# A change to a kernel

A Trainium2 kernel in raw Bass. Each change is traced through the code before it is run; then its result is given, and at the end why.

## The inputs

From the reference program:

~~~python
D_MODEL = 1024
BATCH = 1
SEQ = 512
DEPTH = 2
GRID_W = 64
CTX_LEN = 256
N_MIXERS = 2
CHUNK_A = 128
D_A = 2 * D_MODEL
GROUPS_A = 8
RET_HEADS = 4
RET_DK = D_MODEL // RET_HEADS
RET_DV = 2 * RET_DK
RET_CHUNK = 128
QK_W = RET_HEADS * RET_DK
V_W = RET_HEADS * RET_DV
B_IN_W = 2 * QK_W + 3 * V_W
ROPE_BASE = 10000.0
D_FF = 4 * D_MODEL
LN_EPS = 1e-5
DN_ALPHA = (2 * DEPTH) ** 0.25
DN_BETA = (8 * DEPTH) ** -0.25
N_A_LAYERS = (DEPTH + 1) // 2
N_B_LAYERS = DEPTH // 2
kernel_name = 'hybrid_gmlp_retention_deepnorm_dit'
_drawn_inputs = setup_inputs
def setup_inputs(seed: int = 0) -> dict:
    key = jax.random.key(seed)
    ks = jax.random.split(key, 26)
    f32 = jnp.float32
    def nrm(k, shape, scale=1.0):
        return jax.random.normal(k, shape, f32) * scale
    h_idx = jnp.arange(RET_HEADS, dtype=f32)
    decay_base = -(5.0 + h_idx) * jnp.log(2.0)
    return {
        'x': nrm(ks[0], (BATCH, SEQ, D_MODEL)),
        'c': nrm(ks[1], (BATCH, D_MODEL)),
        'ctx': nrm(ks[2], (BATCH, CTX_LEN, D_MODEL)),
        'c_ctx': nrm(ks[3], (D_MODEL,)),
        'ada_w': nrm(ks[4], (DEPTH, D_MODEL, 6 * D_MODEL), D_MODEL ** -0.5),
        'ada_b': nrm(ks[5], (DEPTH, 6 * D_MODEL), 0.02),
        'ln1_g': 1.0 + nrm(ks[6], (DEPTH, D_MODEL), 0.02),
        'ln1_b': nrm(ks[7], (DEPTH, D_MODEL), 0.02),
        'ln2_g': 1.0 + nrm(ks[8], (DEPTH, D_MODEL), 0.02),
        'ln2_b': nrm(ks[9], (DEPTH, D_MODEL), 0.02),
        'ffn_w1': nrm(ks[10], (DEPTH, D_MODEL, D_FF), D_MODEL ** -0.5),
        'ffn_w2': nrm(ks[11], (DEPTH, D_FF, D_MODEL), D_FF ** -0.5 * DN_BETA),
        'a_w_in': nrm(ks[12], (N_A_LAYERS, D_MODEL, 2 * D_A), D_MODEL ** -0.5),
        'a_b_in': nrm(ks[13], (N_A_LAYERS, 2 * D_A), 0.02),
        'a_ln_g': 1.0 + nrm(ks[14], (N_A_LAYERS, D_A), 0.02),
        'a_ln_b': nrm(ks[15], (N_A_LAYERS, D_A), 0.02),
        'a_w_s': nrm(ks[16], (N_A_LAYERS, GROUPS_A, CHUNK_A, CHUNK_A), CHUNK_A ** -0.5),
        'a_b_s': 1.0 + nrm(ks[17], (N_A_LAYERS, GROUPS_A, CHUNK_A), 0.02),
        'a_w_out': nrm(ks[18], (N_A_LAYERS, D_A, D_MODEL), D_A ** -0.5 * DN_BETA),
        'b_w_in': nrm(ks[19], (N_B_LAYERS, D_MODEL, B_IN_W), D_MODEL ** -0.5),
        'b_decay': jnp.broadcast_to(decay_base, (N_B_LAYERS, 2, RET_HEADS)) + nrm(ks[20], (N_B_LAYERS, 2, RET_HEADS), 0.05),
        'b_w_out': nrm(ks[21], (N_B_LAYERS, V_W, D_MODEL), V_W ** -0.5 * DN_BETA),
    }
def setup_inputs(seed=0):
    import zlib
    import numpy as np
    out = dict(_drawn_inputs(seed))
    spreads = {}
    factors = {'a_b_in': 8.0, 'a_ln_g': 8.0, 'a_ln_b': 8.0, 'a_b_s': 8.0}
    for name, (base, spread) in spreads.items():
        noise = np.random.default_rng([zlib.crc32(name.encode()), seed]).standard_normal(out[name].shape)
        drawn = base * np.exp(spread * noise) if base else spread * noise
        out[name] = jnp.asarray(drawn.astype(out[name].dtype))
    for name, factor in factors.items():
        out[name] = (out[name] * factor).astype(out[name].dtype)
    return out
~~~

## The kernel

This version passes the check below. Parts that the changes do not touch are left out, as marked.

~~~python
import math
from contextlib import ExitStack
import concourse.bass as bass
from concourse import mybir
F32 = mybir.dt.float32
F32R = mybir.dt.float32r
ACT = mybir.ActivationFunctionType
ALU = mybir.AluOpType
P = 128
D = 1024
KC = D // P
LAT, CTX = 4, 2
# ... lines 13 to 20 left out
CH = 4
PIECES_A = 2048 // 512
PIECES_F = 4096 // 512
UNIT = 1024
RAW, SPL = 4, 2
# ... lines 26 to 59 left out
def _mod(group, units, rows=None):
    return [(f"rows{group}", rows, "A") if n == KC - 1 else (f"mod{group}.{n}", None, None) for n in units]
# ... lines 62 to 83 left out
for _x in range(len(CHUNKS)):
    _V0 += _mod(_x, range(KC), 6) + [(f"cols{_x}", 7, "D")]
    if _x in (2, 4, 5):
        _V0 += [(f"unit{[2, 4, 5].index(_x)}", None, None)]
# ... lines 88 to 108 left out
PHASES = [
    ("v0", 1, _V0, dict(units=4, stage=2 * KC, full=2 * KC)),
    ("v", 2, _V, dict(units=4)),
    ("vz", 1, _VZ, dict(units=4)),
    ("rowsum", 1, [("rs0", 4, "A"), ("rs1", 5, "A")], {}),
    ("gmlpa", 1, _GMLP + _DOWN0, dict(units=8, stage=2 * CH, full=2 * CH, add=2 * TILES0)),
    ("gmlp", PIECES_A - 2, _GMLP + _DOWN0M,
     dict(units=8, stage=2 * CH, full=2 * CH, add=2 * TILES0)),
    ("gmlpz", 1, _GMLP + _blocks(LN_ORDER["ln0a"], 4, HALF1["gmlpz"], TILES0 - 1, "ln0a"),
     dict(units=8, stage=2 * CH, full=2 * CH, add=2 * TILES0)),
    ("ln0a", 1, _ln("ln0a"), dict(stage=2 * KC)),
    ("ffn0a", 1, [(x[0], 5, "A") if x[0] == "up1.0" else x for x in _UPS] + _DOWN0, dict(units=8, stage=2 * CH, full=2 * CH, add=2 * TILES0)),
    ("ffn0", PIECES_F - 2, _UPS + _DOWN0M, dict(units=8, stage=2 * CH, full=2 * CH, add=2 * TILES0,
                                                         mods=1)),
    ("ffn0z", 1, _UPS + _blocks(LN_ORDER["ln0b"], 4, HALF1["ffn0z"], TILES0 - 1, "ln0b"),
     dict(units=8, stage=2 * CH, full=2 * CH, add=2 * TILES0, mods=1)),
    ("ln0b", 1, _ln("ln0b"), dict(stage=2 * KC)),
    ("heads", HEADS - 1, _HEAD + _down(LAT, 16), dict(units=20, stage=18, full=16, add=2 * LAT)),
    ("headz", 1, _HEAD + _blocks(LN_ORDER["ln1a"], 16, HALF1["headz"], 1, "ln1a"),
     dict(units=20, stage=18, full=16, add=2 * LAT)),
    ("ln1a", 1, _ln("ln1a"), dict(stage=2 * KC)),
    ("ffn1a", 1, _FFN1 + _down(LAT, 4), dict(units=8, stage=CH, full=CH, add=2 * LAT)),
    ("ffn1", PIECES_F - 2, _STRASSEN, dict(units=8, splits=CH + NPROD, stage=NPROD)),
    ("ffn1z", 1, _FFN1 + [(f"down{h}.{t}", t + LAT * h, "D") for t in range(LAT) for h in range(2)]
     + [(f"down2.{LAT - 1}", 4, "D")],
     dict(units=8, stage=CH, full=CH)),
# ... lines 135 to 141 left out
PER = {}
for _n, _t, _s, _k in PHASES:
    PER[_n] = dict(step=len(_s), A=sum(s[2] == "A" for s in _s), D=sum(s[2] == "D" for s in _s), units=0, mods=0,
                   stage=0, full=0, add=0)
    PER[_n].update(_k)
    PER[_n].setdefault("splits", PER[_n]["units"])
BASE = {}
_sum = dict.fromkeys(PER["v"], 0)
for _n in ORDER:
    BASE[_n] = dict(_sum)
# ... lines 152 to 154 left out
def count(kind, phase, i, j):
    return i * PER[phase][kind] + (BASE[phase][kind] + j + 1)
def before(kind, phase, i=0):
    return i * PER[phase][kind] + BASE[phase][kind]
def step_of(phase, i, label):
    return count("step", phase, i, [s[0] for s in STEPS[phase]].index(label))
# ... lines 161 to 163 left out
def drained(phase, i, label):
    steps = STEPS[phase]
    at = [s[0] for s in steps].index(label)
    who = steps[at][2]
    mine = [s[0] for s in steps if s[2] == who]
    for order in OTHER_ORDER.get(phase, ()):
        if label in order:
            first = min(mine.index(x) for x in order)
            return who, count(who, phase, i, first + order.index(label))
    return who, count(who, phase, i, mine.index(label))
def implied(phase, label):
    if phase.startswith("ffn0") and label in ("up0.0", "up0.1") or phase == "ffn1" and label in ("up2.0", "up3.0"):
        return False
    return phase.startswith("ffn") and label.startswith("up") or phase in ("heads", "headz") and label in ("q0", "q1", "k0", "k1")
def occupants(phase, i, label):
    steps = STEPS[phase]
    at = [s[0] for s in steps].index(label)
# ... lines 181 to 185 left out
    if not (isinstance(i, int) and i == 0) and not implied(phase, label):
        same = [s for s in steps if s[1] == bank][-1]
        who, value = drained(phase, i, same[0])
        found.append((who, value - PER[phase][who]))
        if isinstance(i, int):
            return found
    for p in reversed(ORDER[:ORDER.index(phase)]):
# ... lines 193 to 197 left out
def build(nc, w_units, mod0_units, mod1_units, xT_d, x_d, ctx_d, cols_d, cvec_d, wsT_d, bs_d, bv_d, ln_d, decay_d, dist_d, rope_d,
          small_d, out_d):
    keep = ExitStack()
    with keep:
        def sem(name):
            return keep.enter_context(nc.semaphore(name))
        def sb(name, shape, dt=F32, scope=keep):
            return scope.enter_context(nc.sbuf_tensor(name, shape, dt))
        hT_hi = sb("hT_hi", [P, KC, TOK0], F32R)
        hT_lo = sb("hT_lo", [P, KC, TOK0], F32R)
        raw = sb("raw", [P, RAW, UNIT])
# ... lines 209 to 289 left out
        scr = sb("scr", [P, TILES0, TOKL], scope=in_heads)
        gs = sb("gs", [P, LAT, DV], scope=in_heads)
        y = sb("y", [P, LAT, DV], scope=in_heads)
        dec = sb("dec", [P, 2, 768], scope=in_heads)
        rope = sb("rope", [P, 2, TOKL], scope=in_heads)
        in_heads.close()
        lnbc1 = sb("lnbc1", [P, 2, D], scope=layer1)
        in_v1 = [sb(f"in_v1_{x}", [P, UNIT], F32R, layer1) for x in ("hi", "lo")]
        ln_st1 = sb("ln_st1", [P, 6, 2 * P], scope=layer1)
        sb("pad2", [P, 512], scope=layer1)
        xw1_hi = sb("xw1_hi", [P, 3, UNIT], F32R, layer1)
        xw1_lo = sb("xw1_lo", [P, 3, UNIT], F32R, layer1)
        in_scr = [sb(f"in_scr_{x}", [P, UNIT], F32R, layer1) for x in ("hi", "lo")]
        acc = sb("acc", [P, 5, 2, 512], scope=layer1)
        sraw = sb("sraw", [P, 4, 512], scope=layer1)
        layer1.close()
        at_sums = ExitStack()
        sb("pad5", [P, 2 * PW + 2 * D + 2 * UNIT], scope=at_sums)
        wsum = sb("wsum", [P, 4, UNIT], scope=at_sums)
        at_sums.close()
        bank = [keep.enter_context(nc.psum_tensor(f"bank{b}", [P, 512], F32)) for b in range(8)]
        w_in = [sem(f"w_in{s}") for s in range(RAW)]
        unit0_in = sem("unit0_in")
        unit0_hi = sem("unit0_hi")
        unit0_lo = sem("unit0_lo")
        h0_full = sem("h0_full")
# ... lines 316 to 323 stand in the diff
        combined = sem("combined")
        fold_mul = sem("fold_mul")
        folded = [sem(f"folded{t}") for t in range(LAT)]
        const_in = sem("const_in")
        cvec_in = sem("cvec_in")
        rope_in = sem("rope_in")
        xT_in = [sem(f"xT_in{x}") for x in range(len(CHUNKS))]
        mode_in = [[sem(f"mode_in{x}_{g}") for g in range(len(MOD_LOADS[x]))] for x in range(EIGHTHS)]
        modq_in = [sem(f"modq_in{s}") for s in range(2 * SLOTS_M0)]
        sel_ready = sem("sel_ready")
        res_in = sem("res_in")
        bv_in = sem("bv_in")
        lnbc_in = sem("lnbc_in")
        dec_in = sem("dec_in")
        out_done = sem("out_done")
        hi_done = sem("hi_done")
        lo_done = sem("lo_done")
        pe_step = sem("pe_step")
        act_drain = sem("act_drain")
        dve_drain = sem("dve_drain")
        stage_full = sem("stage_full")
        stage_hi = sem("stage_hi")
        stage_lo = sem("stage_lo")
        sc_zero = sem("sc_zero")
        sc_ready = sem("sc_ready")
        col_ready = sem("col_ready")
# ... lines 350 to 392 left out
        def unit_in(phase, i, k):
            u = BASE[phase]["units"] + k
            value = 16 * (u // RAW + 1) + i * (16 * PER[phase]["units"] // RAW)
            if u % RAW == 1:
                value -= 16 * (i if phase == "ffn1" else PIECES_F - 2 if phase == "ffn1z" else 0)
            return u % RAW, value
        xw0 = [(xw0_hi[:, n, :], xw0_lo[:, n, :]) for n in range(3)]
        xw1 = [(xw1_hi[:, n, :], xw1_lo[:, n, :]) for n in range(3)]
        XW = {"gmlpz": {5 + n: xw0[n] for n in range(3)}, "ffn0z": {5 + n: xw0[n] for n in range(3)},
              "headz": {17 + n: xw1[n] for n in range(3)},
              "ffn1z": {0: [x[:, :] for x in in_scr], 1: (w_hi[:, 1, :], w_lo[:, 1, :]), 2: (w_hi[:, 0, :], w_lo[:, 0, :]),
                        3: [x[:, :] for x in in_v1], 4: [x[:, :] for x in in_scr], 5: xw1[0], 6: xw1[1], 7: xw1[2]},
              "ffn0a": {1: [x[:, :] for x in in_macc], 2: [x[:, :] for x in in_mod1]},
              "heads": {1: [x[:, :] for x in in_mod1], 2: [x[:, :] for x in in_macc]},
              "ffn1a": {1: [x[:, :] for x in in_v1], 2: [x[:, :] for x in in_scr], 3: xw1[1]}}
        LAST = ("gmlpz", "ffn0z", "headz", "ffn1z")
        EARLY_UNITS = (2, 3), (4,), (5,), (6, 7)
        GATED = (4,), (5,), (6, 7), ()
        def halves_of(phase, k, i=0):
            if phase == "ffn1":
                return block_slots[(3, 0, 1, 2)[k % 4]]
            if isinstance(i, int) and i == 0 and k in XW.get(phase, ()):
                return XW[phase][k]
            s = (BASE[phase]["units"] + k + sum(ORDER.index(z) < ORDER.index(phase) for z in LAST)) % SPL
            return w_hi[:, s, :], w_lo[:, s, :]
        block_slots = [(w_hi[:, 1, :], w_lo[:, 1, :]), (w_hi[:, 0, :], w_lo[:, 0, :]), [x[:, :] for x in in_v1],
                       [x[:, :] for x in in_scr]]
        BLOCK_END = [f"up{c}.0" for c in range(CH)] + [f"q{q}.1" for q, _, _ in PRODUCTS]
        B11, B12, B22, B21 = range(4)
        T3, T1, T2, T4 = range(4)
        S3, S1, S2, S4 = range(4)
# ... lines 424 to 431 stand in the diff
        a12, a22 = gy[:, :, 0:256], gy[:, :, 256:512]
        s_of = [two(sraw[:, x, :]) for x in range(4)]
        OPERANDS = [a11, s_of[S3], a12, a22, s_of[S1], s_of[S2], s_of[S4]]
        def operand_halves(n):
            if n < 4:
                return two(pa_hi[:, n * 512:(n + 1) * 512]), two(pa_lo[:, n * 512:(n + 1) * 512])
            at = slice(2 * (n - 4), 2 * (n - 4) + 2)
            return hT_hi[:, at, TOKL:TOK0], hT_lo[:, at, TOKL:TOK0]
        def block_used(p, n):
            if n >= CH:
                return step_of("ffn1", p, BLOCK_END[n - 4])
            if p:
                return step_of("ffn1", p - 1, ("q5.1", "q6.1", "q3.1", "q4.1")[n])
            return step_of("ffn1a", 0, UNIT_END["ffn1a"][(2, 6, 7, 1)[n]])
        def ln_stage(phase, m, w):
            if m < 2:
                return stage[:, m, 0:w]
            if phase == "ln1a":
                return ln_st1[:, m - 2, 0:w]
            return ln_st0[:, m - 2, 0:w]
        def mod_done(phase, i, g, n):
            return step_of(phase, i, f"rows{g}" if n == KC - 1 else f"mod{g}.{n}")
        BASE_RES = {"start": 0, "ln0a": TILES0, "ln0b": 2 * TILES0, "ln1a": 2 * TILES0 + LAT,
                    "ln1b": 2 * TILES0 + 2 * LAT}
        BASE_STAT = {"v": 0, "ln0a": TILES0, "ln0b": 2 * TILES0, "heads": 3 * TILES0,
                     "ln1a": 3 * TILES0 + 8 * HEADS, "ln1b": 3 * TILES0 + 8 * HEADS + LAT}
# ... lines 458 to 499 left out
        def _(sp):
            def weights(u, i=0, per=0):
                if u >= RAW:
                    sp.wait_ge(lo_done, i * per + (u - RAW + 1))
                sp.dma_start(raw[:, u % RAW, :], w_units[i * per + u]).then_inc(w_in[u % RAW], 16)
# ... lines 505 to 542 left out
            sp.dma_start(raw[:, 0, 0:512], w_units[0, :, 0:512]).then_inc(unit0_in, 16)
            load_xT(0)
            for x in range(1, EIGHTHS):
                load_eighth(sp, x, 0)
                load_eighth(sp, x, 1)
                if x == 1:
                    sp.dma_start(raw[:, 0, 512:UNIT], w_units[0, :, 512:UNIT]).then_inc(w_in[0], 16)
# ... lines 550 to 573 left out
            at = BASE["gmlpa"]["units"]
# ... lines 575 to 591 left out
            at = BASE["ffn0a"]["units"]
# ... lines 593 to 602 left out
            def piece(p, units):
                for k in range(8):
                    weights(at + k, p, 8)
                    for n in units.get(k, ()):
# ... lines 607 to 615 left out
            with nc.sync.Fori(0, PIECES_F - 2) as i:
                piece(i, {1: (0, 1), 2: (2, 3), 3: (4, 5), 4: (6, 7)})
            sp.wait_ge(res_base, BASE_RES["ln0a"] + TILES0)
            load_lnbc(lnbc0, 2)
            piece(PIECES_F - 2, {0: (0, 1, 2), 1: (3, 4), 2: (5, 6), 3: (7,)})
            sp.wait_ge(dve_drain, drained("ffn0z", 0, "cols0")[1])
            sp.dma_start(rope[:, :, :], rope_d).then_inc(rope_in, 16)
            store_gate(2, 1, 2, 1)
            store_gate(3, 1, 5, 1)
            sp.wait_ge(rows_out, 96)
            sp.wait_ge(dve_drain, drained("ffn0z", 0, f"down1.{LAT - 1}")[1])
            load_gate(2, 1)
            def weights_from(first, n):
                with nc.sync.Fori(0, n // RAW) as i:
                    for k in range(RAW):
                        weights(first + k, i, RAW)
                for k in range(n // RAW * RAW, n):
                    weights(first + k)
            at = BASE["ffn1a"]["units"] + 2
            weights_from(BASE["heads"]["units"] + RAW, at - BASE["heads"]["units"] - RAW)
            weights(at)
            weights(at + 1)
            sp.wait_ge(pe_step, step_of("headz", 0, "ob0"))
            load_lnbc(lnbc1, 4)
            sp.wait_ge(dve_drain, drained("headz", 0, "down1.0")[1])
            load_gate(3, 1)
            for u in range(at + 2, at + 10):
# ... lines 643 to 655 stand in the diff
                    sp.wait_ge(res_base, BASE_RES["ln1a"] + LAT)
                    load_lnbc(lnbc1, 6)
                for x in range(4):
# ... lines 659 to 672 stand in the diff
                sp.wait_ge(lo_done, before("splits", "ffn1z") + k + 1)
                load(BASE["ffn1z"]["units"] + CH + k, k)
            def store(t, c):
                sp.dma_start(out_d[t * P:(t + 1) * P, c], res_lat[:, t, c]).then_inc(out_done, 16)
            for t in range(2):
                sp.wait_ge(out_ready, t + 1)
                store(t, slice(0, D))
            for h in range(2):
                sp.wait_ge(out_ready, 3 + h)
                store(2, slice(h * 512, (h + 1) * 512))
            for n, at in enumerate(LAST_PARTS[LAT - 1][:2]):
                sp.wait_ge(out_last, n + 1)
                store(LAT - 1, at)
            sp.wait_ge(out_done, 16 * (LAT + 3))
        @block.tensor
        def _(pe):
            def free(phase, i, label):
                for who, value in occupants(phase, i, label):
                    pe.wait_ge(DRAIN[who], value)
            def mm3(out, s_hi, s_lo, m_hi, m_lo, first, last):
                nc.tensor.matmul(out, s_hi, m_hi, start=first, stop=False)
                nc.tensor.matmul(out, s_hi, m_lo, start=False, stop=False)
                return nc.tensor.matmul(out, s_lo, m_hi, start=False, stop=last)
            def feature_unit(phase, i, k, groups, fresh=None):
                pe.wait_ge(lo_done, before("splits", phase, i) + (k + 1))
                hi, lo = halves_of(phase, k, i)
                for label, a, b in groups:
                    free(phase, i, label)
                    out = bank[dict((x[0], x[1]) for x in STEPS[phase])[label]][:, 0:b - a]
                    for kc in range(KC):
                        if fresh:
                            pe.wait_ge(stage_lo, before("stage", fresh[0]) + (KC if b > fresh[1] else 0) + kc + 1)
# ... lines 705 to 708 left out
            def token_units(phase, i, k0, name, tiles, between=()):
                between = dict(between)
                for q in range(4):
                    k = k0 + q
                    pe.wait_ge(lo_done, before("splits", phase, i) + (k + 1))
# ... lines 714 to 729 left out
            def down(phase, i, k0, tiles, a_hi, a_lo, ready, late=None, rows=None, columns=None):
                for half in range(2):
                    for q in range(2):
                        k = k0 + 2 * half + q
                        pe.wait_ge(lo_done, before("splits", phase, i) + (k + 1))
# ... lines 735 to 779 left out
            def down_blocks(phase, k0, order, a_hi, a_lo, ready, ln_phase=None, late=None, rows=None, columns=None):
                banks = dict((x[0], x[1]) for x in STEPS[phase])
                seen = set()
                def part(t, half, q):
                    k = k0 + 2 * half + q
                    if k not in seen:
                        seen.add(k)
                        pe.wait_ge(lo_done, before("splits", phase) + (k + 1))
# ... lines 788 to 826 left out
            def mods(x, units=range(KC)):
                if 0 in units:
                    free("v0", 0, f"rows{x}")
                for n in units:
# ... lines 831 to 880 left out
            def high_first(phase, ln_phase, first, other, rest=()):
                banks = dict((x[0], x[1]) for x in STEPS[phase])
                def part(k, group, g, pair, low):
# ... lines 884 to 886 left out
                    if pair == 0 and not low:
                        pe.wait_ge(lo_done, before("splits", phase) + k + 1)
                        free(phase, 0, label)
                    pe.wait_ge(stage_lo if low else stage_hi, before("stage", ln_phase) + KC * g + 2 * pair + 2)
# ... lines 891 to 905 left out
                part(1, other, 0, 0, False)
                part(1, other, 0, 1, False)
# ... lines 908 to 910 left out
                part(1, other, 0, 2, False)
                part(1, other, 0, 0, True)
                ln(ln_phase, 1, range(4, KC))
                part(1, other, 0, 1, True)
                part(1, other, 0, 3, False)
                part(0, first, 0, 3, True).then_inc(pe_step, 1)
                part(1, other, 0, 2, True)
# ... lines 918 to 922 left out
                part(1, other, 0, 3, True).then_inc(pe_step, 1)
# ... lines 924 to 934 left out
            def opening(kc, tiles, kinds):
# ... lines 936 to 938 left out
                for t in tiles:
                    tt = slice(t * P, (t + 1) * P)
                    for kind in kinds:
                        if t == 0 and kind < 2:
# ... lines 943 to 946 left out
                            else:
                                pe.wait_ge((hi_done, lo_done)[kind], k + 1)
# ... lines 949 to 1017 left out
            def ffn0(phase, p, first=False):
# ... lines 1019 to 1023 left out
                def rows():
                    pe.wait_ge(mod_used, PIECES_F * KC if phase == "ffn0z" else p * KC + KC)
# ... lines 1026 to 1039 left out
            with nc.tensor.Fori(0, PIECES_F - 2) as p:
# ... lines 1041 to 1106 left out
            def first_units():
# ... lines 1108 to 1120 left out
                def both(g, pair, low):
                    pe.wait_ge(stage_lo if low else stage_hi, before("stage", "ln1a") + KC * g + 2 * pair + 2)
                    for k in range(2):
                        part(g, k, pair, low)
                for k in range(2):
                    pe.wait_ge(lo_done, before("units", "ffn1a") + (k + 1))
# ... lines 1127 to 1136 left out
                for k in range(2):
                    for pair in range(KC // 2):
                        pe.wait_ge(stage_lo, before("stage", "ln1a") + KC + 2 * pair + 2)
                        last = part(1, k, pair, True)
                    last.then_inc(pe_step, 1)
            def last_blocks(ready):
                banks = dict((x[0], x[1]) for x in STEPS["ffn1z"])
                seen = set()
                def part(t, n, cs):
                    at = LAST_PARTS[t][n]
                    for c in cs:
                        k = CH + 2 * (at.start // 512) + c // 2
                        if k not in seen:
                            seen.add(k)
                            pe.wait_ge(lo_done, before("splits", "ffn1z") + (k + 1))
# ... lines 1152 to 1170 left out
            def ffn1(phase, p, first=False):
# ... lines 1172 to 1182 left out
            def strassen(p):
                for c in range(CH):
                    feature_unit("ffn1", p, c, [(f"up{c}.0", 0, TOKL)])
                for n, (q, b, opens) in enumerate(PRODUCTS):
                    pe.wait_ge(lo_done, before("splits", "ffn1", p) + CH + n + 1)
                    pe.wait_ge(stage_lo, count("stage", "ffn1", p, n))
                    hi, lo = halves_of("ffn1", CH + n, p)
                    a_hi, a_lo = operand_halves(n)
                    for t in range(2):
                        free("ffn1", p, f"q{q}.{t}")
# ... lines 1193 to 1202 left out
            ffn1("ffn1a", 0, True)
            for p in range(PIECES_F - 2):
                strassen(p)
            ffn1("ffn1z", 0)
        @block.scalar
        def _(act):
            def split_hi(phase, i, k, used):
                if isinstance(i, int) and count("units", phase, i, k) > TOTAL["units"]:
                    return
                s, value = unit_in(phase, i, k)
                if phase == "ffn1z" and k >= CH:
                    act.wait_ge(gated, k - CH + 1)
                else:
                    act.wait_ge(w_in[s], value)
                if used is not None:
                    act.wait_ge(pe_step, used)
                nc.scalar.activation(halves_of(phase, k, i)[0], raw[:, s, :], ACT.Copy).then_inc(hi_done, 1)
            def stage_split(phase, i, j, out, width):
                q = BASE[phase]["stage"] + j
                src = stage[:, q % 2, 0:width]
                if len(out.shape) == 3:
                    src = src.rearrange("p (a b) -> p a b", a=out.shape[1])
                nc.scalar.activation(out, src, ACT.Copy).then_inc(stage_hi, 1)
            def used_unit(phase, i, k):
                return step_of(phase, i, UNIT_END[phase][k])
            def block_hi(p, n):
                if p == PIECES_F - 2:
# ... lines 1230 to 1236 stand in the diff
                    act.wait_ge(w_in[s], value)
                    src = raw[:, s, :]
                act.wait_ge(pe_step, block_used(p, n))
                nc.scalar.activation(halves_of("ffn1", n, p)[0], src, ACT.Copy).then_inc(hi_done, 1)
            def operand_hi(p, n):
                if n in (0, 2, 3):
                    act.wait_ge(dve_drain, drained("ffn1", p, "up1.0" if n == 0 else "up3.0")[1])
                else:
                    act.wait_ge(s_sum, 4 * p + {1: S3, 4: S1, 5: S2, 6: S4}[n] + 1)
                nc.scalar.activation(operand_halves(n)[0], OPERANDS[n], ACT.Copy).then_inc(stage_hi, 1)
            def strassen(p):
                def relu(c):
                    act.wait_ge(pe_step, step_of("ffn1", p, f"up{c}.0"))
                    if c > 1:
                        act.wait_ge(dve_drain, drained("ffn1", p, f"up{c - 2}.0")[1])
                    nc.scalar.activation(rbuf[:, c % 2, :], bank[(6, 7, 2, 3)[c]][:, :], ACT.Relu).then_inc(relu_done, 1)
                block_hi(p, 2)
                block_hi(p, 3)
                relu(0)
                block_hi(p, 4)
                relu(1)
                block_hi(p, 5)
                operand_hi(p, 0)
                operand_hi(p, 1)
                relu(2)
# ... lines 1262 to 1281 left out
            def ln(phase):
# ... lines 1283 to 1291 left out
                for g, (t0, t1) in enumerate(LN_GROUPS[phase]):
                    v, w = (0 if t0 < LAT else 1), (t1 - t0) * P
                    for kc in range(0, KC, 2):
# ... lines 1295 to 1299 left out
                        act.wait_ge(stage_lo, BASE[phase]["stage"])
# ... lines 1301 to 1311 left out
                act.wait_ge(stage_lo, BASE[phase]["stage"] + 2 * KC)
# ... lines 1313 to 1330 left out
            for x, (a, b) in enumerate(CHUNKS):
                mod_rows("v0", 0, x, rbuf[:, 0, 0:2 * P * (b - a)], 6, step_of("v0", 0, f"cols{x - 1}") if x else None)
                if x == 0:
                    act.wait_ge(unit0_in, 16)
                    nc.scalar.activation(w_hi[:, 0, 0:512], raw[:, 0, 0:512], ACT.Copy).then_inc(unit0_hi, 1)
                if x == 1:
                    act.wait_ge(w_in[0], 16)
                    nc.scalar.activation(w_hi[:, 0, 512:UNIT], raw[:, 0, 512:UNIT], ACT.Copy).then_inc(hi_done, 1)
# ... lines 1339 to 1353 left out
            for n, (phase, i) in enumerate(V_PIECES):
                split_hi(phase, i, 1, before("step", phase, i))
# ... lines 1356 to 1373 left out
            for p in range(PIECES_A):
                phase, i = A_PIECES[p]
                begin = before("step", phase, i)
                for c in range(CH):
                    split_hi(phase, i, c + 1, begin if c == 0 else used_unit(phase, i, c - 1))
                    for g in range(2):
                        j = 2 * c + g
                        q = before("stage", phase, i) + j
                        act.wait_ge(pe_step, step_of(phase, i, f"u{c}.{g}"))
                        act.wait_ge(stage_full, before("full", phase, i) + j - 1)
# ... lines 1384 to 1403 left out
            def ffn(phase, i, groups, width, a_hi):
                begin = before("step", phase, i)
                for c in range(CH):
# ... lines 1407 to 1412 left out
                    elif phase == "ffn1z":
                        for k in EARLY_UNITS[c]:
                            split_hi(phase, i, k, used_unit(phase, i, 0) if k == CH else
                                     block_used(PIECES_F - 2, k) if k < CH else None)
# ... lines 1417 to 1421 left out
                    for g in range(groups):
                        j = groups * c + g
                        q = BASE[phase]["stage"] + j
                        act.wait_ge(pe_step, step_of(phase, i, f"up{c}.{g}"))
                        act.wait_ge(stage_full, before("full", phase, i) + (j - 1))
# ... lines 1427 to 1434 left out
                if phase == "ffn0z":
                    split_hi("heads", 0, 0, used_unit(phase, i, CH - 1))
                    act.wait_ge(mod_used, PIECES_F * KC)
# ... lines 1438 to 1449 left out
            with nc.scalar.Fori(0, PIECES_F - 2) as p:
# ... lines 1451 to 1454 left out
            def head(phase, i, h, first=False):
# ... lines 1456 to 1462 left out
                act.wait_ge(stage_full, before("full", phase, i))
# ... lines 1464 to 1532 left out
            scale_lnbc(2, lnbc1)
            ln("ln1a")
            ffn("ffn1a", 0, 1, TOKL, act_hi1)
            for p in range(PIECES_F - 2):
                strassen(p)
            ffn("ffn1z", 0, 1, TOKL, act_hi1)
            def to_psum(b, row, c, label):
                act.wait_ge(dve_drain, drained("ffn1z", 0, label)[1])
                nc.scalar.activation(bank[b][:, 0:c.stop - c.start], lnbc1[:, row, c], ACT.Copy).then_inc(row_in_psum, 1)
# ... lines 1542 to 1558 left out
        def _(dve):
# ... lines 1560 to 1564 left out
            def split_lo(phase, i, k):
                if isinstance(i, int) and count("units", phase, i, k) > TOTAL["units"]:
                    return
                dve.wait_ge(hi_done, count("splits", phase, i, k))
                s, _ = unit_in(phase, i, k)
                hi, lo = halves_of(phase, k, i)
                tt(lo, raw[:, s, :], f32(hi), ALU.subtract).then_inc(lo_done, 1)
            def stage_lo_part(phase, i, j, out, hi, width):
                q = BASE[phase]["stage"] + j
# ... lines 1574 to 1578 left out
            def stage_slot(phase, i, j, width):
                q = BASE[phase]["stage"] + j
# ... lines 1581 to 1620 left out
            def ln_pair(phase, g, kc, between=None):
# ... lines 1622 to 1625 left out
                q = BASE[phase]["stage"] + j
# ... lines 1627 to 1630 left out
                dve.wait_ge(stage_lo, q - 2 if m >= 2 else BASE[phase]["stage"])
# ... lines 1632 to 1651 left out
            def drain(phase, i, half, t, tiles):
                e = BASE[phase]["add"] + half * tiles + t
                dve.wait_ge(pe_step, step_of(phase, i, f"down{half}.{t}"))
                if not (isinstance(i, int) and e + i * PER[phase]["add"] < 2):
                    dve.wait_ge(res_added, count("add", phase, i, half * tiles + t) - 2)
                tt(gy[:, e % 2, :], bank[t][:, :], gate_of(t)[:, half * 512:(half + 1) * 512], ALU.mult)\
                    .then_inc(dve_drain, 1)
            def block_lo(p, n):
                if p == PIECES_F - 2:
                    split_lo("ffn1z", 0, n)
                    return
                dve.wait_ge(hi_done, count("splits", "ffn1", p, n))
                src = wsum[:, BLOCK_SUM[n], :] if n in BLOCK_SUM else raw[:, BLOCK_RAW[n] if n >= CH else n, :]
                hi, lo = halves_of("ffn1", n, p)
                tt(lo, src, f32(hi), ALU.subtract).then_inc(lo_done, 1)
            def down(phase, i, k0, tiles, then=None):
                if phase not in ("heads", "ffn1a"):
                    split_lo(phase, i, k0 + 1)
                split_lo(phase, i, k0 + 2)
                if then:
                    then()
                for t in range(tiles):
                    drain(phase, i, 0, t, tiles)
                split_lo(phase, i, k0 + 3)
                if phase == "ffn1a":
                    block_lo(0, 0)
                else:
                    split_lo(phase, i, k0 + 4)
                for t in range(tiles):
                    drain(phase, i, 1, t, tiles)
            C11, C12, C21, Z57, SUM16 = range(5)
            INTO = {1: (SUM16, ALU.add, 6, 1), 7: (Z57, ALU.subtract, 5, 1), 2: (C11, ALU.add, 2, 1), 4: (C21, ALU.add, 4, 1),
                    5: (Z57, ALU.add, 7, 0), 6: (SUM16, ALU.add, 1, 0), 3: (C12, ALU.add, 3, 1)}
            def strassen(p):
                def square(c):
                    dve.wait_ge(pe_step, step_of("ffn1", p, f"up{c}.0"))
                    if p == 0 and c == 2:
                        dve.wait_ge(res_added, before("add", "ffn1"))
# ... lines 1690 to 1695 stand in the diff
                        dve.wait_ge(s_sum, 4 * p + x)
                    a, b, op = ((a11, a21, ALU.subtract), (a21, a22, ALU.subtract), (s_of[S1], a11, ALU.subtract),
                                (a12, s_of[S2], ALU.add))[x]
                    tt(s_of[x], a, b, op).then_inc(s_sum, 1)
                def operand_lo(n):
                    dve.wait_ge(stage_hi, count("stage", "ffn1", p, n))
                    hi, lo = operand_halves(n)
                    tt(lo, OPERANDS[n], f32(hi), ALU.subtract).then_inc(stage_lo, 1)
                def accumulate(q):
                    a, op, last, back = INTO[q]
                    b = dict((x[0], x[1]) for x in PRODUCTS)[q]
                    for t in range(2):
                        dve.wait_ge(pe_step, step_of("ffn1", p, f"q{q}.{t}"))
                        if p >= back:
                            dve.wait_ge(dve_drain, drained("ffn1", p - back, f"q{last}.{t}")[1])
                        else:
                            dve.wait_ge(acc_zero, 1)
                        tt(acc[:, a, t, :], acc[:, a, t, :], bank[b + t][:, :], op).then_inc(dve_drain, 1)
                block_lo(p, 2)
# ... lines 1715 to 1726 stand in the diff
                operand_lo(2)
                operand_sum(S2)
                operand_lo(3)
                block_lo(p, 7)
                operand_sum(S4)
                accumulate(1)
                operand_lo(4)
                block_lo(p, 8)
                accumulate(7)
                operand_lo(5)
                block_lo(p, 9)
                accumulate(2)
                operand_lo(6)
                block_lo(p, 10)
                accumulate(4)
                accumulate(5)
                block_lo(p + 1, 0)
                accumulate(6)
                block_lo(p + 1, 1)
                accumulate(3)
            def whole(a):
                return acc[:, a, :, :]
            def combine(parts):
                for a, op in parts:
                    dve.wait_ge(dve_drain, drained("ffn1", PIECES_F - 3, "q3.1")[1])
                    tt(whole(a), whole(a), whole(SUM16), op).then_inc(combined, 1)
            def gate_sum(a, half, done):
                dve.wait_ge(dve_drain, drained("ffn1", PIECES_F - 3, "q3.1")[1])
# ... lines 1755 to 1758 left out
            def drain_block(phase, j, order):
                t, half = order[j // 2], j % 2
                e = BASE[phase]["add"] + j
# ... lines 1762 to 1766 left out
            def first_half(phase, n, order):
                dve.wait_ge(res_added, before("add", phase) + 2 * n + 1)
                nc.vector.bn_stats(out=bst[:, order[n], 0, :], in_=res(order[n])[:, 0:512])
            def second_half(phase, n, ln_phase):
                t = LN_ORDER[ln_phase][n]
                dve.wait_ge(res_added, before("add", phase) + 2 * n + 2)
# ... lines 1773 to 1801 left out
            def final_blocks(phase):
                dve.wait_ge(lnbc_in, 128)
                g = lnbc1[:, 0, :]
# ... lines 1805 to 1854 left out
            def h0(x):
# ... lines 1856 to 1861 left out
                for j in js:
# ... lines 1863 to 1869 left out
                    if j == 1:
                        dve.wait_ge(unit0_hi, 1)
                        tt(w_lo[:, 0, 0:512], raw[:, 0, 0:512], f32(w_hi[:, 0, 0:512]), ALU.subtract).then_inc(unit0_lo, 1)
                    if x == 1 and j == js[1]:
                        dve.wait_ge(hi_done, 1)
                        tt(w_lo[:, 0, 512:UNIT], raw[:, 0, 512:UNIT], f32(w_hi[:, 0, 512:UNIT]), ALU.subtract)\
                            .then_inc(lo_done, 1)
# ... lines 1877 to 1956 left out
            dve.wait_ge(dve_drain, before("D", "rowsum"))
# ... lines 1958 to 1967 left out
            dve.wait_ge(act_drain, before("A", "gmlpa"))
            dve.wait_ge(const_in, N_CONST + 32)
            for p in range(PIECES_A):
# ... lines 1971 to 1974 left out
                for c in range(CH):
# ... lines 1976 to 1986 left out
                    for h in range(2):
                        j = 2 * c + h
                        q = before("stage", phase, i) + j
# ... lines 1990 to 2015 left out
            def mod_products(phase, i, n, vectors):
                first = PIECES_F * KC - 2 * KC if phase == "ffn0z" else i * KC
# ... lines 2018 to 2041 left out
            def gate_unit(k):
                slot, value = unit_in("ffn1z", 0, k)
                dve.wait_ge(w_in[slot], value)
                half = (k - CH) // 2
                w = raw[:, slot, :].rearrange("p (a b) -> p a b", a=2)
                tt(w, w, gate_lat[:, half * 512:(half + 1) * 512].unsqueeze(1).to_broadcast([P, 2, 512]), ALU.mult)\
                    .then_inc(gated, 1)
            def ffn(phase, i, groups, width, a_hi, a_lo, tiles, vectors=0):
                share = [0, 5, 10, 14, 16] if phase == "ffn0z" else [0, 2, 4, 6, 8]
                for c in range(CH):
# ... lines 2052 to 2071 left out
                    for g in range(groups):
                        j = groups * c + g
                        q = BASE[phase]["stage"] + j
# ... lines 2075 to 2090 left out
            dve.wait_ge(act_drain, before("A", "ffn0a"))
# ... lines 2092 to 2095 left out
            with nc.vector.Fori(PIECES_MIXED, PIECES_F - 2) as p:
                ffn("ffn0", p, 2, HALF0, act_hi0, act_lo0, TILES0, 1)
            dve.wait_ge(dve_drain, before("D", "ffn0z"))
# ... lines 2099 to 2102 left out
            dve.wait_ge(act_drain, before("A", "heads"))
# ... lines 2104 to 2107 left out
            def head(phase, i, h, first=False):
# ... lines 2109 to 2150 left out
                def decayed(way, j0, full0, keys, splits):
                    for n, (kt, a, m, w) in enumerate(keys):
# ... lines 2153 to 2158 left out
                        if n in splits:
                            split_lo(phase, i, splits[n])
# ... lines 2161 to 2215 left out
            dve.wait_ge(act_drain, before("A", "ffn1a"))
            dve.wait_ge(gate_in, 96)
            ffn("ffn1a", 0, 1, TOKL, act_hi1, act_lo1, LAT)
            for p in range(PIECES_F - 2):
# ... lines 2220 to 2227 left out
        def _(pool):
# ... lines 2229 to 2235 left out
            def add_one(phase, i, half, t, tiles):
                j = half * tiles + t
                e = BASE[phase]["add"] + j
                pool.wait_ge(dve_drain, drained(phase, i, f"down{half}.{t}")[1])
                if e >= 2 * tiles or not isinstance(i, int):
                    pool.wait_ge(res_added, count("add", phase, i, j) - 2 * tiles)
# ... lines 2242 to 2247 left out
            def add_blocks(phase, ln_phase, adds):
                order = LN_ORDER[ln_phase]
                def add_block(j):
                    t, half = order[j // 2], j % 2
                    e = BASE[phase]["add"] + j
                    pool.wait_ge(dve_drain, drained(phase, 0, f"down{half}.{t}")[1])
                    pool.wait_ge(res_added, before("add", phase))
# ... lines 2255 to 2263 left out
            def ln(phase, k, lnbc, tiles):
                pool.wait_ge(lnbc_scaled, k + 1)
                pool.wait_ge(stage_lo, before("stage", phase) + 2 * KC)
# ... lines 2267 to 2273 left out
            def ln_scale(phase, k, lnbc, tiles):
                pool.wait_ge(lnbc_scaled, k + 1)
                pool.wait_ge(stage_lo, before("stage", phase) + 2 * KC)
# ... lines 2277 to 2280 left out
            def ln_shift(added, lnbc, tiles):
                pool.wait_ge(res_added, added)
                for t in range(tiles):
                    for h in range(2):
                        c = slice(h * 512, (h + 1) * 512)
                        last = gt(res(t)[:, c], res(t)[:, c], lnbc[:, 1, c], ALU.add)
                    last.then_inc(res_base, 1)
# ... lines 2288 to 2308 left out
            pool.wait_ge(res_mul, 2 * (BASE_RES["ln0b"] - TILES0))
            add("ffn0a", 0, TILES0)
            with nc.gpsimd.Fori(0, PIECES_MIXED) as p:
                add("ffn0", p, TILES0)
            for half in range(2):
                p = PIECES_MIXED + half
                for h in range(2):
                    for t in range(TILES0):
                        add_one("ffn0", p, h, t, TILES0)
                    shift_some(count("add", "ffn0", p, h * TILES0 + TILES0 - 1), half, range(3 * h, 3 * h + 3))
            for p in range(PIECES_MIXED + 2, PIECES_F - 2):
                add("ffn0", p, TILES0)
            add_blocks("ffn0z", "ln0b", 2 * TILES0)
            ln("ln0b", 1, lnbc0, LAT)
            pool.wait_ge(res_base, BASE_RES["ln1a"])
            def head_powers(h):
                for t in range(LAT):
                    power("heads", h, t, t)
                for n, t in enumerate(reversed(range(LAT))):
                    power("heads", h, LAT + n, 4 + t)
            with nc.gpsimd.Fori(0, HEADS - 1) as h:
                head_powers(h)
                add("heads", h, LAT)
            head_powers(HEADS - 1)
            pool.wait_ge(y_step, 8 * HEADS)
            add_blocks("headz", "ln1a", 2 * LAT)
# ... lines 2335 to 2355 stand in the diff
                part = acc[:, 0:2, t, :] if t < 2 else acc[:, 2:4, t - 2, :]
                nc.gpsimd.dma_start(res(t).rearrange("p (a b) -> p a b", a=2), part, accum_op=ALU.add).then_inc(folded[t], 16)
            def last_shift(t, c, done, out=0):
                pool.wait_ge(scaled, done)
                last = gt(res(t)[:, c], res(t)[:, c], lnbc1[:, 1, c], ALU.add)
                if out:
                    last.then_inc(out_ready, 1)
            h0, h1 = slice(0, 512), slice(512, D)
            power("ln1b", 0, 0, 0)
            last_shift(0, h0, 1)
            power("ln1b", 0, 1, 1)
            pool.wait_ge(end_step, 2)
            last_shift(0, h1, 1, 1)
            last_shift(1, h0, 2)
            last_shift(1, h1, 2, 1)
            power("ln1b", 0, 2, 2)
            last_shift(2, h0, 3, 1)
            last_shift(2, h1, 4, 1)
            power("ln1b", 0, 3, 3)
            last_shift(3, slice(768, D), 5, 1)
def kernel(**inputs):
    import numpy as _np
    import concourse.bacc as _bacc
    from concourse import mybir as _mybir
    from concourse.bass_utils import run_bass_kernel_spmd as _run
    a = {k: _np.asarray(v) for k, v in inputs.items()}
# ... lines 2382 to 2387 left out
    def ffn_units(w1, w2):
        for p in range(PIECES_F):
            yield feature_units(w1[:, p * 512:(p + 1) * 512])
            yield token_units(w2[p * 512:(p + 1) * 512])
    def units():
        w_in, w_out = a["a_w_in"][0], a["a_w_out"][0]
        yield token_units(w_in[:, 2048:])
        for p in range(PIECES_A):
            yield feature_units(w_in[:, p * 512:(p + 1) * 512])
            yield token_units(w_out[p * 512:(p + 1) * 512])
        yield from ffn_units(a["ffn_w1"][0], a["ffn_w2"][0])
        w_in, w_out = a["b_w_in"][0], a["b_w_out"][0]
        for h in range(HEADS):
            yield feature_units(w_in[:, h * DK:(h + 1) * DK])
            yield feature_units(w_in[:, 1024 + h * DK:1024 + (h + 1) * DK])
            for part in range(3):
                at = 2048 * (part + 1) + h * DV
                yield token_units(w_in[:, at:at + DV])
# ... lines 2406 to 2417 left out
    arrays = {
        "w_units": _np.concatenate(list(units())),
# ... lines 2420 to 2447 left out
~~~

## The check

Each version is built for the chip and then run in the instruction-level simulator with its race detector on. The run must end, and the outputs must be finite and agree with the reference within bounds. A version can fail by a data race, a semaphore race, a deadlock, NaN or inf, wrong values, a read of memory that it has not written, or a refusal by the build. The simulator fills memory that was never written with NaN and refuses most reads of bytes that still belong to an earlier tile.

## Change 1, to the kernel above

~~~diff
--- before.py
+++ after.py
@@ -316,8 +316,8 @@
         h0_hi = sem("h0_hi")
         mod0_in = [sem(f"mod0_in{s}") for s in range(SLOTS_M0)]
         mod1_in = [sem(f"mod1_in{s}") for s in range(SLOTS_M1)]
-        t_base = [sem(f"t_base{x}") for x in range(4)]
-        t_sum = [sem(f"t_sum{x}") for x in range(4)]
+        t_base = sem("t_base")
+        t_sum = sem("t_sum")
         s_sum = sem("s_sum")
         relu_done = sem("relu_done")
         acc_zero = sem("acc_zero")
@@ -424,8 +424,7 @@
         BLOCK_RAW = {CH: B11, CH + 2: B21, CH + 6: B22}
         BLOCK_SUM = {CH + 1: T3, CH + 3: T4, CH + 4: T1, CH + 5: T2}
         UNIT_OF = (0, 2, 3, 1)
-        T_BASE = {T3: B12, T1: B11, T2: B22, T4: B21}
-        T_SPLIT = {T3: CH + 1, T4: CH + 3, T1: CH + 4, T2: CH + 5}
+        T_ORDER = (T1, T3, T2, T4)
         def two(ap):
             return ap.rearrange("p (a b) -> p a b", a=2)
         a11, a21 = stage[:, :, 0:256], stage[:, :, 256:512]
@@ -643,13 +642,12 @@
                 weights(u)
             def load(u, slot):
                 sp.dma_start(raw[:, slot, :], w_units[u]).then_inc(w_in[slot], 16)
-            def load_base(p, x):
+            def load_base(p):
                 if p:
-                    sp.wait_ge(lo_done, before("splits", "ffn1", p - 1) + T_SPLIT[x] + 1)
-                sp.dma_start(wsum[:, x, :], w_units[BASE["ffn1"]["units"] + 8 * p + CH + UNIT_OF[T_BASE[x]]]).then_inc(t_base[x], 16)
+                    sp.wait_ge(lo_done, before("splits", "ffn1", p - 1) + CH + 2)
+                sp.dma_start(wsum[:, T3, :], w_units[BASE["ffn1"]["units"] + 8 * p + CH + UNIT_OF[B12]]).then_inc(t_base, 16)
             sp.wait_ge(pe_step, step_of("ffn1a", 0, "up3.0"))
-            for x in (T3, T1, T2, T4):
-                load_base(0, x)
+            load_base(0)
             for p in range(PIECES_F - 2):
                 at, split = BASE["ffn1"]["units"] + 8 * p, before("splits", "ffn1", p)
                 if p == 2:
@@ -659,14 +657,12 @@
                     sp.wait_ge(lo_done, split + x + 1)
                     load(at + 9 if x == B12 else at + CH + UNIT_OF[x], x)
                 sp.wait_ge(lo_done, split + CH + 1)
+                sp.wait_ge(t_sum, 4 * p + T_ORDER.index(T1) + 1)
                 load(at + 8, B11)
                 if p < PIECES_F - 3:
-                    load_base(p + 1, T3)
+                    load_base(p + 1)
                 sp.wait_ge(lo_done, split + CH + 3)
                 load(at + 11, B21)
-                if p < PIECES_F - 3:
-                    for x in (T4, T1, T2):
-                        load_base(p + 1, x)
                 sp.wait_ge(lo_done, split + CH + NPROD)
                 load(at + 10, B22)
             for k in range(CH):
@@ -1230,7 +1226,7 @@
                     split_hi("ffn1z", 0, n, block_used(p, n))
                     return
                 if n in BLOCK_SUM:
-                    act.wait_ge(t_sum[BLOCK_SUM[n]], 16 * (p + 1))
+                    act.wait_ge(t_sum, 4 * p + T_ORDER.index(BLOCK_SUM[n]) + 1)
                     src = wsum[:, BLOCK_SUM[n], :]
                 else:
                     s, value = unit_in("ffn1", p, CH + BLOCK_RAW[n] if n >= CH else n)
@@ -1690,6 +1686,15 @@
                     dve.wait_ge(relu_done, CH * p + c + 1)
                     tt((stage, gy)[c // 2][:, c % 2, :], bank[(6, 7, 2, 3)[c]][:, :], rbuf[:, c % 2, :], ALU.mult)\
                         .then_inc(dve_drain, 1)
+                def weight_sum(x):
+                    if x == T1:
+                        dve.wait_ge(t_base, 16 * (p + 1))
+                    s, value = unit_in("ffn1", p, CH + {T1: B11, T3: B22, T2: B22, T4: B21}[x])
+                    dve.wait_ge(w_in[s], value)
+                    if x in (T2, T4):
+                        dve.wait_ge(t_sum, 4 * p + T_ORDER.index(x))
+                    other = wsum[:, {T1: T3, T3: T3, T2: T1, T4: T2}[x], :]
+                    tt(wsum[:, x, :], other, raw[:, s, :], ALU.add).then_inc(t_sum, 1)
                 def operand_sum(x):
                     dve.wait_ge(dve_drain, drained("ffn1", p, "up1.0" if x == S3 else "up3.0")[1])
                     if x in (S2, S4):
@@ -1715,12 +1720,16 @@
                 block_lo(p, 3)
                 square(0)
                 block_lo(p, 4)
+                weight_sum(T1)
+                weight_sum(T3)
                 square(1)
                 operand_sum(S3)
                 operand_lo(0)
                 block_lo(p, 5)
                 operand_lo(1)
+                weight_sum(T2)
                 square(2)
+                weight_sum(T4)
                 block_lo(p, 6)
                 square(3)
                 operand_sum(S1)
@@ -2335,21 +2344,8 @@
             ln_scale("ln1a", 2, lnbc1, LAT)
             pool.wait_ge(res_mul, 2 * (BASE_RES["ln1b"] - TILES0))
             add("ffn1a", 0, LAT)
-            def weight_sum(p, x):
-                pool.wait_ge(t_base[x], 16 * (p + 1))
-                if x == T2:
-                    pool.wait_ge(t_sum[T1], 16 * (p + 1))
-                if x == T4:
-                    pool.wait_ge(t_sum[T2], 16 * (p + 1))
-                at = BASE["ffn1"]["units"] + 8 * p + CH
-                other = (w_units[at + UNIT_OF[B22]], w_units[at + UNIT_OF[B12]], wsum[:, T1, :], wsum[:, T2, :])[x]
-                nc.gpsimd.dma_start(wsum[:, x, :], other, accum_op=ALU.add).then_inc(t_sum[x], 16)
             nc.gpsimd.memset(acc[:, :, :, :], 0.0).then_inc(acc_zero, 1)
-            for p in range(PIECES_F - 2):
-                for x in (T3, T1, T2, T4):
-                    weight_sum(p, x)
-                if p == 0:
-                    ln_shift(before("add", "ffn1"), lnbc1, LAT)
+            ln_shift(before("add", "ffn1"), lnbc1, LAT)
             pool.wait_ge(res_base, BASE_RES["ln1b"])
             for t in range(LAT):
                 pool.wait_ge(fold_mul, 2 if t < 2 else 4)
~~~

### Trace

1. Hunks, in order.
- Semaphores: the lists `t_base[x]` and `t_sum[x]` become one semaphore each.
- Tables: `T_BASE` and `T_SPLIT` go, and `T_ORDER = (T1, T3, T2, T4)` comes in.
- Sync queue: only `wsum[:, T3, :]` is loaded, with B12. Loads for T1, T2 and T4 go. `load(at + 8, B11)` gains a wait on `t_sum`.
- ScalarE `block_hi`: it waits on `t_sum >= 4p + index + 1`.
- VectorE: a new `weight_sum(x)` reads `raw` and `wsum` and writes `wsum`. It is placed after `block_lo(p, 4)` (T1, T3), after `operand_lo(1)` (T2), and after `square(2)` (T4).
- Pool: the accumulating DMAs go. `ln_shift` follows the `acc` memset directly.

2. Are the values unchanged? With T3, T1, T2, T4 = 0..3, the old code gave T3 = B12 + B22, T1 = B11 + B12, T2 = B22 + T1 and T4 = B21 + T2. The new `other` picks `wsum[T3]` for T1, and at that point it holds plain B12. Adding raw B11 gives T1. T3 then becomes B12 + B22 in place. T2 is `wsum[T1]` + B22, and T4 is `wsum[T2]` + B21. All four sums match. T1 must run before T3 overwrites B12, and the call order `weight_sum(T1)` then `weight_sum(T3)` does that.

3. Do the raw slots hold those blocks? SP runs `load(at + 9 if x == B12 else at + CH + UNIT_OF[x], x)`, so slots 0, 2 and 3 get B11, B22 and B21, while slot 1 gets the next piece's unit. `weight_sum` uses k = 4, 6, 6, 7, the same keys `block_hi` forms from `CH + BLOCK_RAW[n]`. The slot-1 correction in `unit_in` is not reached. For one slot, piece p adds two loads, and `i * (16 * 8 // 4)` is 32p, so the value tracks them. Each read waits on `w_in[s]` on VectorE itself, so nothing rests on ScalarE having waited.

4. Is the T3 base ready and correctly counted? Loads occur once before the loop and then for p = 0..4 as `load_base(p + 1)`, six in all for p = 0..5. `dve.wait_ge(t_base, 16 * (p + 1))` needs 16 at p = 0, 48 at p = 2 and 96 at p = 5. Can two base loads be in flight and mix their partial increments, as the Trainium skill's DMA page warns? Load p+1 waits for `lo_done` at `before(...) + CH + 2`, which is block 5's low split. That comes after `weight_sum(T1)`, which waited for load p in full. No mixing is possible.

5. Does that load overwrite a live T3? Readers are T1's sum, T3's own sum, and block 5's high and low splits. The low split waits on `hi_done` and is last on VectorE, a strict FIFO by the Trainium skill's TensorE page. Its `lo_done` increment gates the load, so all readers precede it.

6. Are the raw slots reloaded too early?
- Slot 0: `weight_sum(T1)` comes after `block_lo(p, 4)`, so `lo_done` alone would not cover its read. The added `sp.wait_ge(t_sum, 4 * p + 0 + 1)` does.
- Slot 3: T4's sum precedes `block_lo(p, 6)`, and the load waits for `split + CH + 3`. Covered.
- Slot 2: T3 and T2 read it, and the reload waits for block 10, which is later than both. Covered.
No further increment of these `w_in` semaphores can reach a VectorE wait early, since the reload follows the reader.

7. Is every read after write between VectorE sums waited for? The Trainium skill's VectorE page says DRAIN does not make a same-engine read after write safe. T2 reads `wsum[T1]` after `t_sum >= 4p + 2`, so T1 and T3 are complete. T4 reads `wsum[T2]` after `4p + 3`. T3 reads DMA data already awaited by T1 in the same queue. Low splits of T sums wait for `hi_done`, whose producer waited for `t_sum`. T3 writes where T1 just read: a write behind an earlier read, with no wait between the two.

8. Are ScalarE thresholds right? Block 5 (T3) waits for 4p+2, block 7 (T4) for 4p+4, block 8 (T1) for 4p+1 and block 9 (T2) for 4p+3. At p = 0 they are 2, 4, 1, 3; at p = 3, 14, 16, 13, 15; at p = 5, 22, 24, 21, 23. Four increments per piece come from one engine in `T_ORDER`, so each level names one instruction. Only VectorE increments `t_sum`.

9. Can the next piece's sums hit values still needed? `wsum[T1]` is rewritten at p+1 after block 8's low split, which itself waited for ScalarE's high split. T2 and block 9 are similar, as are T4 and block 7. At p = 0, the memory under T1, T2 and T4 was guarded by SP's `wait_ge(pe_step, step_of("ffn1a", 0, "up3.0"))`. Does VectorE skip it? The single base load is still issued after that wait, and T1 waits for its completion, so all later sums inherit it.

10. Is there a cycle? ScalarE runs high splits 2, 3, relu 0, 4, relu 1, then 5, which waits for T3. VectorE reaches T3 after low split 4, needing high split 4 only, already earlier. T1 needs B11, loaded after low split 0; T3 needs B22, loaded after low split 2. T4 needs B21, loaded after low split 3, and sits after `square(2)`, which needs relu 2. The printed ScalarE order reaches relu 2 after `operand_hi(p, 1)`. The order after it is left out, but the T sums it waits for depend on nothing after relu 2. SP's new T1 wait needs only slot loads already issued and the base from the previous iteration. Nothing closes a loop.

11. What went with the removed Pool block? `ln_shift` now runs before piece 0's sums, but it touches `res` and `lnbc1` only and waits for `res_added`. SP replaces `lnbc1` at p = 2 after `res_base` reaches `BASE_RES["ln1a"] + LAT`, which that shift increments. `acc_zero` keeps its place. Removed waits on `t_base` and `t_sum` guarded only the removed DMAs.

12. Legality: each sum is [128, 1024] float32, both inputs and the output in SBUF, starting at partition 0, so the two-quadrant hazard does not arise. There is no new allocation, and fewer semaphores. The names `T_BASE` and `T_SPLIT` have no use left in the printed lines.

13. No fault is found. The riskiest new access is T1's late read of raw slot 0, closed by `sp.wait_ge(t_sum, 4 * p + T_ORDER.index(T1) + 1)`. Next is the in-place T3 sum, which stands behind T1, with the base load held back by its `lo_done` gate. The forecast is a pass, with small doubt left for the omitted ScalarE order.

Verdict before the run: it passes the check (chance of passing: 90 in 100).

### Result

The version passed the check. It also gave the right result on a Trainium2 chip.

## Why change 1 passed

A near version failed with a data race:

~~~text
RaceCondition: Single-core race (core 0)
WRITE(raw) without proper synchronization with prior op READ(raw) which is DVE instruction #1491, but this WRITE is only synchronized with DVE instructions through #1490. The current op is SDMA packets on HWDGE queue of SP (qSPDynamicHW) engines 0,1,2,3,4,5,6,7,8,9,10,11,12,13,14,15 (#362 on engine 0).
Prior Instruction I-15071 : DVE TensorTensor wait:S[w_in0]>=832 out=[dt.float32@wsum_set+1024:[[4096, 128], [1, 1024]]] in=[dt.float32@wsum_set:[[4096, 128], [1, 1024]], dt.float32@raw_set:[[4096, 128], [1, 1024]]] op=AluOpType.add  update:S[t_sum]++1
[cut]
~~~

From that version to this one:

~~~diff
--- before.py
+++ after.py
@@ -658,4 +658,5 @@
                     load(at + 9 if x == B12 else at + CH + UNIT_OF[x], x)
                 sp.wait_ge(lo_done, split + CH + 1)
+                sp.wait_ge(t_sum, 4 * p + T_ORDER.index(T1) + 1)
                 load(at + 8, B11)
                 if p < PIECES_F - 3:
~~~

The easiest place to break is raw slot 0. On VectorE, `weight_sum(T1)` reads it after `block_lo(p, 4)`. That low split raises `lo_done` to `split + CH + 1`, so SP's wait on `lo_done` covers the split's read but not the sum's. `sp.wait_ge(t_sum, 4 * p + T_ORDER.index(T1) + 1)` covers the sum: `t_sum` reaches 4p + 1 only when T1's add completes, and only then does `load(at + 8, B11)` overwrite the slot.

The near version lacks just that wait. Its message names the pair. DVE instruction #1491 waits on `w_in0`, reads `wsum` at its start (T3) and `raw` at its start (slot 0), and writes `wsum_set+1024` (T1). The SP DMA's write was synchronized only through #1490, likely the low split of block 4. The rule, that a wait on a compute instruction's increment covers that engine's compute work up to that instruction and nothing issued later, comes from the message and the code.

Slots 2 and 3 need no such wait. The T3 and T2 reads precede `block_lo(p, 10)`, and T4's precedes `block_lo(p, 6)`; the reloads wait for those splits. The same-engine chains T1 to T2 and T2 to T4 wait on `t_sum`; the Trainium skill's VectorE page says DRAIN does not make a same-engine read after write safe. The unmodified design read `w_units` for these sums, so no sum touched `raw`.

The trace in hindsight. The forecast was right. Step 6 decided it: it saw that "`lo_done` alone would not cover its read" for slot 0 and named the wait that the near version lacks. One clause of step 11 is false: "`ln_shift` now runs before piece 0's sums". The sums are now on VectorE and `ln_shift` is on Pool, and no printed wait puts the shift before them. The conclusion stands, because the shift touches neither `raw` nor `wsum`. Step 10 left ScalarE's order after relu 2 open; the pass settles that this order does not deadlock. The other users of the memory under `wsum` in step 9 are partly in left-out lines, and the check found no race there.

To carry over. When a new compute reader of a buffer slot is placed after the instruction whose semaphore frees that slot, check that the reload also waits for something that proves the new reader complete, such as its own increment, that of a later compute instruction on the same engine, or that of an instruction that itself waited for one of these, slot by slot.
